# A change to a kernel

A Trainium2 kernel in Tile. Each change is traced through the code before it is run; then its result is given, and at the end why.

## The inputs

From the reference program:

~~~python
D_MODEL = 1024
BATCH = 1
SEQ = 512
DEPTH = 1
CTX_LEN = 256
GRID_W = 64
CHUNK = 64
EPS = 1e-6
GLA_HEADS = 4
GLA_DK = D_MODEL // 2
GLA_DV = D_MODEL
GLA_DK_HEAD = GLA_DK // GLA_HEADS
GLA_DV_HEAD = GLA_DV // GLA_HEADS
GLA_RANK = 16
GLA_TAU = 16.0
MLSTM_HEADS = 4
MLSTM_DK = D_MODEL // 2
MLSTM_DV = D_MODEL
MLSTM_DK_HEAD = MLSTM_DK // MLSTM_HEADS
MLSTM_DV_HEAD = MLSTM_DV // MLSTM_HEADS
MLSTM_CONV = 3
D_FF = -(-8 * D_MODEL // (3 * 256)) * 256
IN_SIZES = (GLA_DK, GLA_DK, GLA_DV, GLA_DV, 2 * GLA_RANK,
            MLSTM_DK, MLSTM_DK, MLSTM_DV, MLSTM_DV, 4 * MLSTM_HEADS,
            2 * D_MODEL)
N_IN = sum(IN_SIZES)
kernel_name = 'hybrid_gla_mlstm_prefix_dit_block'
_first_inputs = setup_inputs
_narrow_inputs = setup_inputs
~~~

The reference program's inputs, by name, type and shape:

~~~text
x: float32 [1, 512, 1024]
c: float32 [1, 1024]
ctx: float32 [1, 256, 1024]
c_ctx: float32 [1024]
w_ada: float32 [1, 1024, 6144]
b_ada: float32 [1, 6144]
norm1_g: float32 [1, 1024]
w_in: float32 [1, 1024, 8240]
gla_w_up: float32 [1, 2, 16, 512]
gla_b_dec: float32 [1, 2, 512]
gla_norm_g: float32 [1, 1024]
mlstm_conv_w: float32 [1, 3, 1024]
mlstm_conv_b: float32 [1, 1024]
mlstm_b_gate: float32 [1, 4, 4]
mlstm_norm_g: float32 [1, 1024]
w_br_gla: float32 [1, 1024, 1024]
w_br_mlstm: float32 [1, 1024, 1024]
w_out: float32 [1, 1024, 1024]
norm2_g: float32 [1, 1024]
w_ffn_in: float32 [1, 1024, 5632]
w_ffn_out: float32 [1, 2816, 1024]
final_g: float32 [1024]
~~~

## The kernel

This version passes the check below. Parts that the changes do not touch are left out, as marked.

~~~python
from contextlib import ExitStack
import numpy as np
import concourse.bass as bass
import concourse.tile as tile
from concourse import mybir
from concourse._compat import with_exitstack
F32 = mybir.dt.float32
F32R = mybir.dt.float32r
I32 = mybir.dt.int32
AF = mybir.ActivationFunctionType
ALU = mybir.AluOpType
PSUM = bass.MemoryType.PSUM
P = 128
D = 1024
SEQ = 512
CTX = 256
TOK = CTX + SEQ
NK = D // P
GRID_W = 64
ROWS = SEQ // GRID_W
CH = 128
NCH = TOK // CH
H = 4
DKH = 128
DVH = 256
TAU = 16.0
NFF = 22
EPS = 1e-6
BIG = 1e30
QSCALE = DKH ** -0.5
BLK = 1032
NRAW, NHI, NLO = 3, 4, 4
R_P3 = 0.6
W2A, W2B, M2 = 3, 2, (4, 1, 1, 0)
LOADS = """
    a10 a11 a30 c1 a12 c0 a13 a33 a32 a31 a20 w0 a21 a01 w1 x0 a22 x1 x2 a00 x3 a23 a02 a03
"""
WHOLE = "00 02 03 10 11 12 13 21 22 30 31 32"
ORDER = """
# ... lines 40 to 45 left out
TCARGS = dict(schedule_with_timeline_sim=True)
EW = NCH * (CH + 1)
V_BADA = 0
V_N1 = 48
V_N2 = 56
V_FIN = 64
V_GN = 72
V_MN = 80
V_CW = 88
V_CB = 112
V_BDEC = 120
V_BI = 128
V_BF = 129
NV = 130
@with_exitstack
def block_kernel(ctx: ExitStack, tc: tile.TileContext, a, out):
    nc = tc.nc
    vec, act, pool, pe, sync = nc.vector, nc.scalar, nc.gpsimd, nc.tensor, nc.sync
    cst = ctx.enter_context(tc.tile_pool(name="cst", bufs=1))
    wp = ctx.enter_context(tc.tile_pool(name="wp", bufs=1))
    bp = ctx.enter_context(tc.tile_pool(name="bp", bufs=1))
    sp = ctx.enter_context(tc.tile_pool(name="sp", bufs=1))
    pp = ctx.enter_context(tc.tile_pool(name="pp", bufs=1, space=PSUM))
    def blk(name, dt=F32):
        return bp.tile([P, BLK], dt, name=name, tag="blk", bufs=29)
    def mid(name):
        return bp.tile([P, EW], F32, name=name, tag="mid", bufs=8)
    def tmp(name, dt=F32):
        return bp.tile([P, 516], dt, name=name, tag="tmp", bufs=7)
    def psm(name):
        return pp.tile([P, 512], F32, name=name, tag="mm", bufs=4)
    def psx(name):
        return pp.tile([P, 512], F32, name=name, tag="mx", bufs=4)
    def small(name, n, bufs=2):
        return sp.tile([P, n], F32, name=name, tag=name, bufs=bufs)
    def vc(i, n=1):
        return vcol[:, i:i + n]
    def interleave(main, fill, rate=1.0):
        due, more = 0.0, True
        for _ in main:
            due += rate
            while more and due >= 1.0:
                due -= 1.0
                more = next(fill, StopIteration) is not StopIteration
        drain(fill)
    def chain(*gens):
        for g in gens:
            yield from g
    def drain(*gens):
        for g in gens:
            for _ in g:
                pass
    ones = cst.tile([P, P], F32, name="ones")
# ... lines 99 to 101 left out
    cc = cst.tile([P, NK, 2], F32, name="cc")
# ... lines 103 to 106 left out
    for n in LOADS.split():
# ... lines 108 to 112 left out
        elif n[0] == "w":
            raw = wp.tile([P, NK, P], F32, name="wraw", tag="wraw", bufs=NRAW)
# ... lines 115 to 121 left out
    vcol = cst.tile([P, NV], F32, name="vcol")
    act.dma_start(vcol, a["vec"])
    ident = cst.tile([P, P], F32, name="ident")
# ... lines 125 to 129 left out
    sel = cst.tile([P, 8], F32R, name="sel")
    def xk(k):
        return xb[k // 2][:, (k % 2) * 512:(k % 2) * 512 + 512]
    def ck(k):
        return cb[k // 4][:, (k % 4) * 256:(k % 4) * 256 + 256]
    silc = cst.tile([P, NK, 4], F32, name="silc")
# ... lines 136 to 138 left out
    epsc = cst.tile([P, 1], F32, name="epsc")
    vec.memset(epsc, EPS)
    halfd = cst.tile([P, P], F32, name="halfd")
    vec.memset(halfd, -0.5 / D)
    def rsqrt(v, n, nm):
        y = small("rs_y" + nm, n)
        t = small("rs_t" + nm, n)
        vec.tensor_scalar(y.bitcast(I32), v.bitcast(I32), 1, None, op0=ALU.logical_shift_right)
        vec.tensor_scalar(y.bitcast(I32), y.bitcast(I32), -1, 0x5F3759DF, op0=ALU.mult, op1=ALU.add)
        for _ in range(3):
            vec.tensor_tensor(t, y, y, op=ALU.mult)
            vec.scalar_tensor_tensor(t, t, -0.5, v, op0=ALU.mult, op1=ALU.mult)
            vec.scalar_tensor_tensor(y, t, 1.5, y, op0=ALU.add, op1=ALU.mult)
        return y
    def sumsq_step(acc, ap, k, eng=vec):
        sq = tmp("sq")[:, :ap.shape[1]] if k else acc
        act.activation(sq, ap, AF.Square)
        if k:
            eng.tensor_tensor(acc, acc, sq, op=ALU.add)
    def part_sum(*parts):
        ps = psx("st")[:, :parts[0].shape[1]]
        for i, t in enumerate(parts):
            pe.matmul(ps, lhsT=halfd, rhs=t, start=i == 0, stop=i == len(parts) - 1)
        return ps
    def inv_seed(y, ps):
        act.activation(y, ps, AF.Abs_reciprocal_sqrt, scale=-2.0, bias=epsc)
    def inv_newton(y, ps):
        t = tmp("rn")[:, :y.shape[1]]
        vec.scalar_tensor_tensor(t, ps, -0.5 * EPS, y, op0=ALU.add, op1=ALU.mult)
        vec.tensor_tensor(t, t, y, op=ALU.mult)
        vec.scalar_tensor_tensor(y, t, 1.5, y, op0=ALU.add, op1=ALU.mult)
    def inv_rms(ps):
        y = tmp("ry")[:, :ps.shape[1]]
        inv_seed(y, ps)
        inv_newton(y, ps)
        return y
    def split(hi, lo, src):
        act.copy(hi, src)
        vec.tensor_tensor(lo, src, hi.bitcast(F32), op=ALU.subtract)
    def wload(src, shape=(P, NK, P)):
        raw = wp.tile(list(shape), F32, name="wraw", tag="wraw", bufs=NRAW)
        sync.dma_start(raw[:, :src.shape[1]], src)
        return raw, src.shape[1]
    def wsplit(raw, n):
        hi = wp.tile(list(raw.shape), F32R, name="whi", tag="whi", bufs=NHI)
        lo = wp.tile(list(raw.shape), F32R, name="wlo", tag="wlo", bufs=NLO)
        split(hi[:, :n], lo[:, :n], raw[:, :n])
        return hi, lo
    def wtile(src, shape=(P, NK, P)):
        return wsplit(*wload(src, shape))
    def wtile_blk(src):
        def v3(name, dt):
            return blk(name, dt)[:, :1024].rearrange("p (k c) -> p k c", c=src.shape[2])
        raw = v3("wraw", F32)
        sync.dma_start(raw, src)
        hi, lo = v3("whb", F32R), v3("wlb", F32R)
        split(hi, lo, raw)
        return hi, lo
    def mm3(ps, wh, wl, xh, xl, first, last):
        pe.matmul(ps, lhsT=wh, rhs=xh, start=first, stop=False)
        pe.matmul(ps, lhsT=wh, rhs=xl, start=False, stop=False)
        pe.matmul(ps, lhsT=wl, rhs=xh, start=False, stop=last)
    s4 = cst.tile([P, NK, 2, 2], F32, name="s4")
    scr = cst.tile([P, NK, 4], F32R, name="scr")
# ... lines 203 to 208 left out
    def uh(k, s=slice(0, 512)):
        return ub[k][:, s]
    def ul(k, s=slice(0, 512)):
        return ub[k][:, slice(s.start + 512, s.stop + 512)]
    def uch(k, s=slice(0, 256)):
        o = (k % 2) * 512
        return ucb[k // 2][:, slice(o + s.start, o + s.stop)]
    def ucl(k, s=slice(0, 256)):
        o = (k % 2) * 512 + 256
        return ucb[k // 2][:, slice(o + s.start, o + s.stop)]
    ps_lr, ps_lrc = psm("ps_lr"), psm("ps_lrc")
    ps_k0, ps_k0c = psm("ps_k0"), psm("ps_k0c")
    lrg = [wp.tile([P, NK, P], F32R, name="whi", tag="whi", bufs=NHI),
           wp.tile([P, NK, P], F32R, name="wlo", tag="wlo", bufs=NLO)]
    gk0 = [wp.tile([P, NK, P], F32R, name="whi", tag="whi", bufs=NHI),
           wp.tile([P, NK, P], F32R, name="wlo", tag="wlo", bufs=NLO)]
    st_ = {}
    lats, ctxs = ([st[1] for st in map(str, ORDER.split()) if st[0] == c and st[1:].isdigit()] for c in "gh")
    def mod_args(op, k):
        if op[0] == "u":
            return uh(k), ul(k), xk(k), bcx, s4[:, k, 1, 0:1], s4[:, k, 0, 0:1]
        return uch(k), ucl(k), ck(k), bcc, s4[:, k, 1, 1:2], s4[:, k, 0, 1:2]
    def g0(ps1, ps2, n, h, l, k, f, e):
        mm3(ps1[:96, :n], lrg[0][:, k, :96], lrg[1][:, k, :96], h, l, f, e)
        mm3(ps2[:, :n], gk0[0][:, k, :], gk0[1][:, k, :], h, l, f, e)
    def step(name):
# ... lines 235 to 267 left out
        elif op == "H":
            g, c = divmod(i, 10)
            hi = [bp.tile([P, EW], F32R, name="ahi", tag="mid", bufs=8)[:, :512] for _ in range(2)]
# ... lines 271 to 273 left out
        elif op == "L":
# ... lines 275 to 277 left out
            lo = wp.tile([P, NK, P], F32R, name="alo", tag=tag, bufs=n).rearrange("p k c -> p (k c)")
# ... lines 279 to 302 left out
        elif op == "S":
            pt = st_.pop(f"T{i}")
            for q in range(2):
                vec.tensor_tensor(s4[:, 2 * i:2 * i + 2, q, :],
                                  pt[:, 4 * q:4 * q + 4].rearrange("p (k n) -> p k n", k=2),
                                  vc(V_BADA + 8 * q + 2 * i, 2).unsqueeze(2).to_broadcast([P, 2, 2]), op=ALU.add)
            vec.scalar_tensor_tensor(s4[:, 2 * i:2 * i + 2, 1, :], s4[:, 2 * i:2 * i + 2, 1, :], 1.0,
                                     vc(V_N1 + 2 * i, 2).unsqueeze(2).to_broadcast([P, 2, 2]),
                                     op0=ALU.add, op1=ALU.mult)
        elif op in ("ut", "ct"):
# ... lines 313 to 315 left out
        elif op in ("uh", "ch"):
            hi, lo, src, bc, scale, shift = mod_args(op, i)
            act.activation(hi, st_[f"{op[0]}t{i}"], AF.Identity, bias=shift)
        elif op in ("ul", "cl"):
            hi, lo, src, bc, scale, shift = mod_args(op, i)
# ... lines 321 to 333 left out
    rmask = cst.tile([P, EW], F32, name="rmask")
    sync.dma_start(rmask, a["rmask"])
    act.copy(sel, selw)
    def proj(w, ps, lat=True):
        for k in range(NK):
            if lat:
                mm3(ps, w[0][:, k, :], w[1][:, k, :], uh(k), ul(k), k == 0, k == NK - 1)
            else:
                mm3(ps[:, :256], w[0][:, k, :], w[1][:, k, :], uch(k), ucl(k), k == 0, k == NK - 1)
    def v_loads(wsrc, gq):
        return [wtile(wsrc[gq, i], (P, 2, 512)) for i in range(4)]
    def v_alloc(aug, nm):
        w_ = 257 if aug else 256
        vb = [blk(f"v{nm}{i}") for i in range(3)]
        return [vb[c // 2][:, (c % 2) * 2 * w_:(c % 2 + 1) * 2 * w_].rearrange("p (h d) -> p h d", d=w_)
                for c in range(NCH)]
# ... lines 350 to 395 left out
    e64 = cst.tile([P, 8, NCH], F32, name="e64")
    gl = cst.tile([P, 8, NCH], F32, name="gl")
    et, qd, kd = {}, {}, {}
    def gla_decay(h):
# ... lines 400 to 404 left out
        for dh in dhs:
            e = mid(f"E{dh}")
            ev = e.rearrange("p (c t) -> p c t", t=CH + 1)
            et[dh] = (e, ev)
            bcol = vc(V_BDEC + dh)
            for t, c0, c1 in tzv[dh]:
                n = (c1 - c0) * CH
# ... lines 412 to 471 left out
    def cbc(ap, n=NCH):
        return ap.unsqueeze(2).to_broadcast([ap.shape[0], n, CH])
    def row(dh):
        return (dh // 4) * 32 + dh
    CHAIN = ((0, 1, 2, 3, 4, 5), (1, 0, 5, 4, 3, 2))
    rrb = blk("rrb", F32R)
    gcol = cst.tile([P, NCH, 8], F32, name="gcol")
    wkc = cst.tile([P, NCH, 8], F32, name="wkc")
    emq = cst.tile([P, 4, 8], F32, name="emq")
    decb = cst.tile([P, 8, NCH], F32, name="decb")
    mcb = cst.tile([P, 8, NCH], F32, name="mcb")
    c6 = cst.tile([64, 6, NCH], F32, name="c6")
    def rev(ap):
        return ap[:, ::-1]
    def mlstm_rows():
        R = slice(0, 64)
# ... lines 488 to 526 left out
        vec.tensor_tensor(gla, gm, mc, op=ALU.max)
        vec.tensor_tensor(dec, mc, gla, op=ALU.subtract)
        vec.tensor_tensor(gv, gv, cbc(mc), op=ALU.max)
# ... lines 530 to 546 left out
        def rows8(pv, o):
            for d in range(2):
                yield pv[:, :, o + 36 * d:o + 36 * d + 4], slice(4 * d, 4 * d + 4)
# ... lines 550 to 573 left out
    def head_norm(ssq, op, nm):
        v = small("hv", 8)
        vec.tensor_scalar(v, ssq, 1.0 / DVH, EPS, op0=ALU.mult, op1=ALU.add)
        r = rsqrt(v, 8, "h")
        for i in range(8):
            o = op[i // 4][:, (i % 4) * DVH:(i % 4 + 1) * DVH]
            vec.tensor_scalar(o, o, r[:, i:i + 1], None, op0=ALU.mult)
    def gla_mix(h0, gv, go):
        hs_ = (h0, h0 + 1)
        am, T = {}, {}
        for h in hs_:
            a2 = blk(f"a2_{h}")
            for d in range(2):
# ... lines 587 to 593 left out
                s3 = s.rearrange("p (c t) -> p c t", t=CH)
                pool.affine_select(s3, s3, [[0, 4], [sgn, CH]], ALU.is_ge, 0.0, base=0, channel_multiplier=-sgn)
                vec.tensor_tensor(qd[dh], qd[dh], cbc(gl[:, dh, 1 + d:5 + d], 4), op=ALU.mult)
            am[h] = a2[:, 0:512]
# ... lines 598 to 627 left out
        for t in range(4):
# ... lines 629 to 636 left out
            for x in range(2):
                jk = tmp("jk")[:, :DVH]
                act.activation(jk, og[:, x * DVH:(x + 1) * DVH], AF.Square, accum_out=ssq[:, 2 * t + x:2 * t + x + 1])
            yield
        head_norm(ssq, go, "g")
        yield
    mq, mk = {}, {}
    def conv(pads, n, j, dst, scale):
        w = [vc(V_CW + i * 8 + j) for i in range(3)]
        t = tmp("cvt")[:, :n]
        vec.tensor_scalar(t, pads[:, 1:n + 1], w[1], vc(V_CB + j), op0=ALU.mult, op1=ALU.add)
        vec.scalar_tensor_tensor(t, pads[:, 0:n], w[0], t, op0=ALU.mult, op1=ALU.add)
        vec.scalar_tensor_tensor(t, pads[:, 2:n + 2], w[2], t, op0=ALU.mult, op1=ALU.add)
        act.activation(dst, t, AF.Sigmoid)
        vec.scalar_tensor_tensor(dst, t, scale, dst, op0=ALU.mult, op1=ALU.mult)
    def pad_copy(ps, n):
        pd = tmp("pd")
        vec.tensor_scalar(pd[:, 0:n + 2:n + 1], ps[:, 0:2], 0.0, 0.0, op0=ALU.min, op1=ALU.max)
        act.copy(pd[:, 1:n + 1], ps[:, :n])
        return pd
    def mlstm_qk(h):
        mk[h] = mid(f"mk{h}")[:, :TOK]
        w = wtile(a["wmqk"][4 + h])
        ps = psm("ps_mk")
        proj(w, ps)
        conv(pad_copy(ps, 512), 512, 4 + h, mk[h][:, CTX:TOK], QSCALE)
        yield
        ps = psm("ps_mkc")
        proj(w, ps, False)
        conv(pad_copy(ps, 256), 256, 4 + h, mk[h][:, 0:CTX], QSCALE)
        yield
        if h % 2 == 0:
            mq["b"] = blk(f"mq{h}")
        mq[h] = mq["b"][:, (h % 2) * 512:(h % 2) * 512 + 512]
        w = wtile(a["wmqk"][h])
        ps = psm("ps_mq")
        proj(w, ps)
        conv(pad_copy(ps, 512), 512, h, mq[h], 1.0)
        yield
    def mlstm_mix(h0, mv, mo):
        hs_ = (h0, h0 + 1)
        pm, qs = {}, {}
        for h in hs_:
            pss = psx("ps_S")
            for t in range(4):
                pe.matmul(pss[:, t * CH:(t + 1) * CH], lhsT=mk[h][:, CTX + t * CH:CTX + (t + 1) * CH],
                          rhs=mq[h][:, t * CH:(t + 1) * CH], start=True, stop=True)
            pmb = blk(f"pm{h}")
            qsb = blk(f"qs{h}")
            for d in range(2):
                dh = d * 4 + h
                one = sel[:, dh:dh + 1].to_broadcast([P, P])
                psd = psx("ps_D")
                pe.matmul(psd, lhsT=one, rhs=rrb[:, :SEQ], start=True, stop=True)
                pm[dh] = pmb[:, d * 512:(d + 1) * 512]
                qs[dh] = qsb[:, d * 512:(d + 1) * 512]
                for t in range(4):
                    s = slice(t * CH, (t + 1) * CH)
                    vec.tensor_scalar(pm[dh][:, s], psd[:, s], gcol[:, 2 + t, dh:dh + 1], 0.0, op0=ALU.add, op1=ALU.min)
                act.activation(pm[dh], pm[dh], AF.Exp)
                sgn = 1 if d == 0 else -1
                p3_ = pm[dh].rearrange("p (c t) -> p c t", t=CH)
                pool.affine_select(p3_, p3_, [[0, 4], [sgn, CH]], ALU.is_ge, 0.0, base=0, channel_multiplier=-sgn)
                for t in range(4):
                    s = slice(t * CH, (t + 1) * CH)
                    act.activation(qs[dh][:, s], psd[:, s], AF.Exp, bias=mcb[:, dh, 2 + t:3 + t])
                vec.tensor_tensor(pm[dh], pss, pm[dh], op=ALU.mult)
                vec.tensor_tensor(qs[dh], qs[dh], mq[h], op=ALU.mult)
                yield
        kw = {}
        def keys(cs, dirs):
            ps = psx("ps_mkT")
            for x in range(4):
                h, c = h0 + x // 2, cs[x % 2]
                pe.transpose(ps[:, x * P:(x + 1) * P], mk[h][:, c * CH:(c + 1) * CH], ident)
            for dd in dirs:
                t = tmp("kw")
                for x in range(2):
                    d = dd if dd is not None else x
                    dst = t[:, :512].rearrange("p (h c t) -> p h c t", h=2, t=P)[:, :, x]
                    src = ps.rearrange("p (h c t) -> p h c t", h=2, t=P)[:, :, x]
                    wk = wkc[:, cs[x], 4 * d + h0:4 * d + h0 + 2]
                    vec.tensor_tensor(dst, src, wk.unsqueeze(2).to_broadcast([P, 2, P]), op=ALU.mult)
                    for h in hs_:
                        o = (h - h0) * 256 + x * P
                        kw[(4 * d + h, cs[x])] = t[:, o:o + P]
        ssq = small("ssq", 8)
        prev, seen = {}, set()
        for i in range(5):
            if i == 0:
                keys((0, 1), (0, 1))
            elif i == 2:
                keys((2, 5), (None,))
            elif i == 3:
                keys((3, 4), (0, 1))
            cn = [mid(f"cn{h}_{i}") for h in hs_]
            for x in range(4):
                h, d = h0 + x // 2, x % 2
                dh, c = 4 * d + h, CHAIN[d][i]
                ps = psx("ps_mU")
                pe.matmul(ps[:, :257], lhsT=kw[(dh, c)], rhs=mv[c][:, h - h0, :], start=True, stop=True)
                cur = cn[x // 2][:, d * 257:d * 257 + 257]
                if i == 0:
                    act.copy(cur, ps[:, :257])
                else:
                    vec.scalar_tensor_tensor(cur, prev[dh], decb[:, dh, c:c + 1], ps[:, :257],
                                             op0=ALU.mult, op1=ALU.add)
                prev[dh] = cur
            yield
            if i == 0:
                continue
            for x in range(4):
                h, d = h0 + x // 2, x % 2
                dh, t = 4 * d + h, CHAIN[d][i + 1] - 2
                s = slice(t * CH, (t + 1) * CH)
                ps = psx("ps_h")
                pe.matmul(ps[:, :257], lhsT=pm[dh][:, s], rhs=mv[2 + t][:, h - h0, :], start=True, stop=False)
                pe.matmul(ps[:, :257], lhsT=qs[dh][:, s], rhs=prev[dh], start=False, stop=True)
                dn = small("dn", 2, 4)
                vec.scalar_tensor_tensor(dn[:, 0:1], ps[:, 256:257], -1.0, emq[:, t, dh:dh + 1],
                                         op0=ALU.mult, op1=ALU.max)
                vec.tensor_tensor(dn[:, 0:1], ps[:, 256:257], dn[:, 0:1], op=ALU.max)
                vec.reciprocal(dn[:, 1:2], dn[:, 0:1])
                o = (t % 2) * 512 + (h - h0) * DVH
                o = mo[t // 2][:, o:o + DVH]
                if (h, t) not in seen:
                    seen.add((h, t))
                    act.activation(o, ps[:, :DVH], AF.Copy, scale=dn[:, 1:2])
                else:
                    vec.scalar_tensor_tensor(o, ps[:, :DVH], dn[:, 1:2], o, op0=ALU.mult, op1=ALU.add)
                    jk = tmp("jk")[:, :DVH]
                    q_ = 2 * t + h - h0
                    act.activation(jk, o, AF.Square, accum_out=ssq[:, q_:q_ + 1])
            yield
        head_norm(ssq, mo, "m")
        yield
    def rowmaj(ap):
        return ap.rearrange("p (c r) -> p r c", r=ROWS)
    def r3(ap):
        return ap.rearrange("p (r c) -> p r c", c=GRID_W)
    def gate(wsrc, func, dst, perm):
        w = wtile(wsrc)
        ps = psm("ps_g")
        proj(w, ps)
        if perm:
            act.activation(r3(dst), rowmaj(ps), func)
        else:
            act.activation(dst, ps, func)
    def halves(n, nm):
        bl_ = [blk(f"{nm}{i}") for i in range((n + 1) // 2)]
        return [bl_[i // 2][:, (i % 2) * 512:(i % 2) * 512 + 512] for i in range(n)]
    def to_feat(o_pairs, gate_, v0, nm):
        ys = []
        drain(feat_gen(o_pairs, gate_, v0, nm, ys))
        return ys
    def feat_gen(o_pairs, gate_, v0, nm, ys):
        for j in range(8):
            ps = psx("ps_t" + nm)
            for t in range(4):
                o = (t % 2) * 512 + (j % 4) * P
                pe.transpose(ps[:, t * P:(t + 1) * P], o_pairs[j // 4][t // 2][:, o:o + P], ident)
            y = tmp("yf")[:, :512]
            vec.scalar_tensor_tensor(y, ps, vc(v0 + j), gate_[j], op0=ALU.mult, op1=ALU.mult)
            yb_ = blk(f"y{nm}{j}", F32R)
            split(yb_[:, 0:512], yb_[:, 512:1024], y)
            ys.append((yb_[:, 0:512], yb_[:, 512:1024]))
            yield
    ws = v_loads(a["wgv"], 0)
    gv = v_alloc(False, "g0")
    interleave(chain(gla_decay(0), gate_rows(), gla_decay(1)),
               v_proj(ws, gv, False, lambda: gq.update({0: wtile_blk(a["wgq"][0])})))
    drain(gla_qk(0), gla_qk(1))
    go = [[blk(f"go{p_}{i}") for i in range(2)] for p_ in range(1)]
    interleave(gla_mix(0, gv, go[0]), chain(gla_decay(2), gla_qk(2), gla_decay(3), gla_qk(3)))
    ws = v_loads(a["wgv"], 1)
    gv = v_alloc(False, "g1")
    go.append([])
    vp, rows, mix = v_proj(ws, gv, False), mlstm_rows(), gla_mix(2, gv, go[1])
    for _ in range(NCH - 1):
        next(vp)
        next(rows, None)
    for _ in range(2):
        next(mix)
    drain(vp, rows)
    ucm = []
    for k in range(NK):
        t = blk(f"ucm{k}", F32R)
        for i, cp in enumerate((act.copy if k % 3 else vec.tensor_copy, vec.tensor_copy)):
            s = slice(512 * i, 512 * i + 512)
            cp(t[:, s].rearrange("p (c r) -> p c r", r=ROWS),
               ub[k][:, s].bitcast(F32).rearrange("p (r c) -> p c r", c=GRID_W))
        ucm.append(t)
    ub[:] = ucm
    go[1] += [blk(f"go1{i}") for i in range(2)]
    interleave(mix, chain(mlstm_qk(0), mlstm_qk(1)))
    ws = v_loads(a["wmv"], 0)
    mv = v_alloc(True, "m0")
    drain(v_proj(ws, mv, True))
    mo = [[blk(f"mo0{i}") for i in range(2)]]
    interleave(mlstm_mix(0, mv, mo[0]), chain(mlstm_qk(2), mlstm_qk(3)))
    ws = v_loads(a["wmv"], 1)
    mv = v_alloc(True, "m1")
    drain(v_proj(ws, mv, True))
    mo.append([blk(f"mo1{i}") for i in range(2)])
    p3 = halves(8, "p3_")
    def p3_gen():
        for j in range(8):
            gate(a["wp3"][j], AF.Silu, p3[j], True)
            yield
    interleave(mlstm_mix(2, mv, mo[1]), p3_gen(), R_P3)
    yg = to_feat(go, p3, V_GN, "g")
    crow = blk("crow")[:, :D]
    sync.dma_start(crow, a["crow"].partition_broadcast(P))
    act.activation(crow, crow, AF.Silu)
    ada = cst.tile([P, 32], F32, name="ada")
    def ada_rows():
        for j in range(32):
            wr = blk("wr")[:, :D]
            sync.dma_start(wr, a["wada_b"][:, j, :])
            pool.tensor_tensor(wr, wr, crow, op=ALU.mult)
            act.activation(wr, wr, AF.Identity, accum_out=ada[:, j:j + 1])
            yield
    def mm_tile(w, ps, ys, s=slice(0, 512)):
        for k in range(NK):
            mm3(ps, w[0][:, k, :], w[1][:, k, :], ys[k][0][:, s], ys[k][1][:, s], k == 0, k == NK - 1)
    ya = halves(8, "ya_")
    def branch_a():
        for j in range(8):
            gate(a["wp10"][j], AF.Sigmoid, ya[j], True)
            w = wtile(a["wbg"][j])
            ps = psm("ps_br")
            mm_tile(w, ps, yg)
            vec.tensor_tensor(ya[j], ps, ya[j], op=ALU.mult)
            yield
    def prod(ps, w, x, first):
        if len(x) == 2:
            x = [[z[:, k * 256:k * 256 + 256] for z in x] for k in range(4)]
        for k in range(4):
            c = slice(k * P, k * P + P)
            for i, (y, z) in enumerate(((0, 0), (0, 1), (1, 0))):
                pe.matmul(ps[:, :256], lhsT=w[y][:, c], rhs=x[k][z], start=first and k + i == 0,
                          stop=k == 3 and i == 2, skip_group_check=not first)
    def flat(t):
        return t.rearrange("p k c -> p (k c)")
    class Pair:
        def __init__(self, src, j):
            self.j = j
            self.raw = [flat(wload(src[2 * j + i])[0]) for i in range(2)]
            self.b11, self.b21 = self.raw[0][:, :512], self.raw[0][:, 512:]
            self.b12, self.b22 = self.raw[1][:, :512], self.raw[1][:, 512:]
            self.g = {}
        def sums(self):
            self.t21, self.t34 = blk("t21")[:, :1024], blk("t34")[:, :1024]
            self.t2, self.t1 = self.t21[:, :512], self.t21[:, 512:]
            self.t3, self.t4 = self.t34[:, :512], self.t34[:, 512:]
        def t(self, n):
            o, p_, q_ = {1: (self.t1, self.b11, self.b12), 2: (self.t2, self.t1, self.b22),
                         3: (self.t3, self.b12, self.b22), 4: (self.t4, self.t2, self.b21)}[n]
            vec.tensor_tensor(o, p_, q_, op=ALU.add)
        def hi(self, n, early=False):
            if n == 4:
                g4 = blk("g4", F32R)
                h, l, src = (g4[:, :512],), (g4[:, 512:1024],), (self.b22,)
            elif early:
                src = {1: lambda: (self.b11, self.b21), 2: lambda: (self.t2, self.t1)}[n]()
                h, l = ([bp.tile([P, EW], F32R, name=f"e{n}", tag="mid", bufs=8)[:, :512] for _ in range(2)]
                        for _ in range(2))
            else:
                src = ({1: lambda: self.raw[0], 2: lambda: self.t21, 3: lambda: self.t34}[n](),)
                h = (flat(wp.tile([P, NK, P], F32R, name=f"g{n}h", tag="whi", bufs=NHI)),)
                l = (flat(wp.tile([P, NK, P], F32R, name=f"g{n}l", tag="wlo", bufs=NLO)),)
            self.g[n] = (h, l, src)
            for x, y in zip(h, src):
                act.copy(x, y)
        def lo(self, n):
            for h, l, src in zip(*self.g[n]):
                vec.tensor_tensor(l, src, h.bitcast(F32), op=ALU.subtract)
        def half(self, n, i=0):
            if len(self.g[n][0]) > 1 or n == 4:
                return self.g[n][0][i], self.g[n][1][i]
            return self.g[n][0][0][:, 512 * i:512 * i + 512], self.g[n][1][0][:, 512 * i:512 * i + 512]
    MAN = {mybir.EngineType.PE, mybir.EngineType.DVE, mybir.EngineType.Activation}
    A, B = slice(0, 256), slice(256, 512)
    gs = {}
    su = {}
    def s_gen():
        def part(k, s):
            return ub[k][:, :1024].bitcast(F32).rearrange("p (h t) -> p h t", h=2)[:, :, s]
        units = []
        for i in range(8):
            t = bp.tile([P, EW], F32R, name="su", tag="mid", bufs=8)
            units += [t[:, 256 * n:256 * n + 256] for n in range(3)]
        f, f3 = blk("sf")[:, :1024], blk("sf3")[:, :1024]
        gs[3] = f3
        def diff(o, x, y):
            d = tmp("sd")[:, :512].rearrange("p (h t) -> p h t", h=2)
            vec.tensor_tensor(d, x, y, op=ALU.subtract)
            vec.tensor_tensor(o, d[:, 0], d[:, 1], op=ALU.add)
        def halve(n):
            su[n] = [(units.pop(0), units.pop(0)) for _ in range(4)]
            for k in range(4):
                act.copy(su[n][k][0], f[:, 256 * k:256 * k + 256])
                vec.tensor_tensor(su[n][k][1], f[:, 256 * k:256 * k + 256], su[n][k][0].bitcast(F32), op=ALU.subtract)
        for k in range(4):
            diff(f[:, 256 * k:256 * k + 256], part(k, B), part(k + 4, B))
            yield
        halve(1)
        yield
        for k in range(4):
            diff(f3[:, 256 * k:256 * k + 256], part(k, A), part(k, B))
            yield
        for n, o, op in ((2, 0, ALU.subtract), (5, 4, ALU.add)):
            for k in range(4):
                for h in range(2):
                    c = f[:, 256 * k:256 * k + 256]
                    vec.tensor_tensor(c, c, part(k + o, A)[:, h], op=op)
                yield
            halve(n)
            yield
    def s3_split():
        su[3] = [(ub[k][:, 256:512], ub[k][:, 768:1024]) for k in range(4)]
        for k in range(4):
            c = gs[3][:, 256 * k:256 * k + 256]
            act.copy(su[3][k][0], c)
            vec.tensor_tensor(su[3][k][1], c, su[3][k][0].bitcast(F32), op=ALU.subtract)
    def gate_slot(w, nx, late, o0, o1):
        U11, U12, U22 = ([(ub[k][:, s], ub[k][:, slice(s.start + 512, s.stop + 512)]) for k in range(k0, k0 + 4)]
                         for k0, s in ((0, A), (4, A), (4, B)))
        X, Y, Z = psm("ps_X"), psm("ps_Y"), psx("ps_Z")
        e1, e2, cc = tmp("e1"), tmp("e2"), tmp("cc")
        p1, u2, q5, u3 = e1[:, :256], e1[:, 256:512], e2[:, :256], e2[:, 256:512]
        prod(X, w.half(1), U11, True)
        late()
        act.copy(p1, X[:, :256])
        if nx:
            nx.sums()
            nx.t(1)
            nx.t(3)
            nx.t(2)
            nx.hi(1)
            nx.t(4)
        prod(Y, w.half(1, 1), U12, True)
        vec.tensor_tensor(p1, Y[:, :256], p1, op=ALU.add)
        if nx:
            nx.lo(1)
            nx.hi(2)
        prod(X, w.half(2), su[2], False)
        act.copy(u2, X[:, :256])
        act.activation(o0[:, A], p1, AF.Sigmoid)
        if nx:
            nx.hi(4)
            nx.lo(2)
        prod(Z, w.half(2, 1), su[1], True)
        act.copy(q5, Z[:, :256])
        if nx:
            nx.hi(3)
            nx.lo(4)
        prod(X, w.half(3), su[3], False)
        act.copy(u3, X[:, :256])
        if nx:
            nx.lo(3)
        vec.tensor_tensor(cc[:, B], q5, u3, op=ALU.subtract)
        prod(Z, w.half(4), su[5], False)
        vec.tensor_tensor(cc[:, A], Z[:, :256], u2, op=ALU.subtract)
        prod(X, w.half(3, 1), U22, False)
        def end():
            act.activation(o0[:, B], X[:, :256], AF.Sigmoid)
            act.activation(o1, cc[:, :512], AF.Sigmoid)
        return end
    interleave(branch_a(), chain(ada_rows(), s_gen()), 6.5)
    vec.tensor_tensor(ada, ada, vc(V_BADA + 16, 32), op=ALU.add)
    g1c, sh2c, sc2c, g2c = (ada[:, 8 * i:8 * i + 8] for i in range(4))
    a2c = cst.tile([P, 8], F32, name="a2c")
    vec.scalar_tensor_tensor(a2c, sc2c, 1.0, vc(V_N2, 8), op0=ALU.add, op1=ALU.mult)
    p8, pbs, ym = [], [], []
    feat = feat_gen(mo, p8, V_MN, "m", ym)
    s3_split()
    w = Pair(a["wp8"], 0)
    w.sums()
    for n in (1, 3, 2, 4):
        w.t(n)
    for n in (1, 2, 3, 4):
        w.hi(n)
        w.lo(n)
    with tc.manual_schedule(engines=MAN):
        late = lambda: None
        for j in range(8):
            t = blk(f"gt{j}")
            o = [t[:, 0:512], t[:, 512:1024]]
            (p8 if j < 4 else pbs).extend(o)
            nx = None
            if j < 7:
                nx = Pair(a["wp8"], j + 1) if j < 3 else Pair(a["wp10"], j + 1)
            late = gate_slot(w, nx, late, *o)
            if 4 < j < 7:
                next(feat)
                next(feat)
            w = nx
        late()
    drain(feat)
    yb = []
    for j in range(8):
        pb = pbs[j]
        w = wtile(a["wbm"][j])
        ps = psm("ps_br")
        mm_tile(w, ps, ym)
        vec.tensor_tensor(pb, ps, pb, op=ALU.mult)
        y = tmp("yf")[:, :512]
        vec.tensor_tensor(r3(y), rowmaj(pb), r3(ya[j]), op=ALU.add)
        t = blk(f"yb{j}", F32R)
        split(t[:, 0:512], t[:, 512:1024], y)
        yb.append((t[:, 0:512], t[:, 512:1024]))
    x1, x1t = [], []
    for i in range(4):
        t = blk(f"x1_{i}")
        x1t.append(t)
        sync.dma_start(t[:, :1024], a["x"][:, 2 * i:2 * i + 2, :])
        x1 += [t[:, 0:512], t[:, 512:1024]]
    def resid(ps, j, s, gcol_):
        vec.scalar_tensor_tensor(x1[j][:, s], ps, gcol_[:, j:j + 1], x1[j][:, s], op0=ALU.mult, op1=ALU.add)
    ww = [wtile_blk(a["wo"][j]) for j in range(4, 8)]
    for j in range(4):
        w = wtile(a["wo"][j])
        ps = psm("ps_wo")
        mm_tile(w, ps, yb)
        resid(ps, j, slice(0, 512), g1c)
    wff = [wtile(a["wfi"][i]) for i in range(4)]
    hf = []
    def h_alloc(j):
        if j < 14:
            if j % 2 == 0:
                st_["hb"] = blk(f"hf{j}")
            hf.append(st_["hb"][:, (j % 2) * 512:(j % 2) * 512 + 512])
        else:
            hf.append(mid(f"hf{j}")[:, :512])
    def wo_half(j, s, acc, k0=0, k1=NK, ps=None):
        ps = ps if ps is not None else psm("ps_wo")
        for k in range(k0, k1):
            mm3(ps[:, :256], ww[j - 4][0][:, k, :], ww[j - 4][1][:, k, :], yb[k][0][:, s], yb[k][1][:, s],
                k == 0, k == NK - 1)
        if k1 == NK:
            resid(ps[:, :256], j, s, g1c)
            sq = tmp("sq")[:, :256]
            act.activation(sq, x1[j][:, s], AF.Square)
            if j < 7:
                vec.tensor_tensor(acc, acc, sq, op=ALU.add)
            return sq
        return ps
    uf, a_hi, a_lo = [], [], []
    def mod2(h, bc):
        s = (A, B)[h]
        due = []
        def lo():
            i_, c_ = due.pop(0)
            vec.tensor_tensor(a_lo[i_][:, c_], uf[i_][:, c_], a_hi[i_][:, c_].bitcast(F32), op=ALU.subtract)
        for k in range(NK):
            i, c = 2 * h + k // 4, slice((k % 4) * 256, (k % 4) * 256 + 256)
            if k % 4 == 0:
                uf.append(blk(f"uf{i}"))
                a_hi.append(blk(f"ah{i}", F32R))
                a_lo.append(blk(f"al{i}", F32R))
            vec.scalar_tensor_tensor(uf[i][:, c], x1[k][:, s], a2c[:, k:k + 1], bc, op0=ALU.mult, op1=ALU.mult)
            act.activation(uf[i][:, c], uf[i][:, c], AF.Identity, bias=sh2c[:, k:k + 1])
            if k in (4, 6):
                lo()
            if k % 2:
                c = slice((k % 4 - 1) * 256, (k % 4 + 1) * 256)
                act.copy(a_hi[i][:, c], uf[i][:, c])
                due.append((i, c))
            yield
        lo()
        lo()
        yield
    def steps(g, n):
        for _ in range(n):
            next(g, None)
    def ff_k(pss, ts, k, h):
        i, c = 2 * h + k // 4, slice((k % 4) * 256, (k % 4) * 256 + 256)
        for ps, w in zip(pss, ts):
            mm3(ps[:, :256], w[0][:, k, :], w[1][:, k, :], a_hi[i][:, c], a_lo[i][:, c], k == 0, k == NK - 1)
    def swiglu_half(pa, pb, j, s):
        sl = tmp("sl")[:, s]
        act.activation(sl, pa, AF.Silu)
        vec.tensor_tensor(hf[j][:, s], sl, pb, op=ALU.mult)
    sb = {}
    def s_sum(n):
        a11, a12, a21, a22 = (u[:, :1024] for u in uf)
        o, p_, q_, op = {1: (a22, a21, a22, ALU.subtract), 3: (a21, a11, a21, ALU.subtract),
                         2: (a11, a22, a11, ALU.subtract), 5: (a12, a12, a11, ALU.add)}[n]
        vec.tensor_tensor(o, p_, q_, op=op)
        sb[n] = (o, blk(f"s{n}h", F32R)[:, :1024], blk(f"s{n}l", F32R)[:, :1024])
    def s_hi(n):
        act.copy(sb[n][1], sb[n][0])
    def s_lo(n):
        vec.tensor_tensor(sb[n][2], sb[n][0], sb[n][1].bitcast(F32), op=ALU.subtract)
    def pair_slot(w, nx, late, first=False):
        j = w.j
        h_alloc(j)
        X, Y, Z = psm("ps_X"), psm("ps_Y"), psx("ps_Z")
        e1, e2, sl, cc = tmp("e1"), tmp("e2"), tmp("sl"), tmp("cc")
        p1, u2, q5, u3 = e1[:, :256], e1[:, 256:512], e2[:, :256], e2[:, 256:512]
        prod(X, w.half(1), A11, True)
        if not first:
            late()
        act.copy(p1, X[:, :256])
        if nx:
            nx.sums()
            nx.t(1)
            nx.t(3)
            nx.t(2)
            if not first:
                nx.hi(1)
            nx.t(4)
        prod(Y, w.half(1, 1), A12, True)
        vec.tensor_tensor(p1, Y[:, :256], p1, op=ALU.add)
        if nx and not first:
            nx.lo(1)
            nx.hi(2)
        prod(X, w.half(2), sb[2][1:], False)
        act.copy(u2, X[:, :256])
        if not first:
            act.activation(sl[:, A], p1, AF.Silu)
        if nx and not first:
            nx.hi(4)
            nx.lo(2)
        prod(Z, w.half(2, 1), sb[1][1:], True)
        act.copy(q5, Z[:, :256])
        if nx and not first:
            nx.hi(3)
            nx.lo(4)
        prod(X, w.half(3), sb[3][1:], False)
        act.copy(u3, X[:, :256])
        if first:
            nx.hi(1)
            act.activation(sl[:, A], p1, AF.Silu)
            late()
            nx.hi(2)
            nx.lo(1)
            nx.hi(4)
            nx.hi(3)
            nx.lo(2)
            nx.lo(4)
        if nx:
            nx.lo(3)
        vec.tensor_tensor(cc[:, B], q5, u3, op=ALU.subtract)
        prod(Z, w.half(4), sb[5][1:], False)
        vec.tensor_tensor(cc[:, A], Z[:, :256], u2, op=ALU.subtract)
        prod(X, w.half(3, 1), A22, False)
        def end():
            act.activation(sl[:, B], X[:, :256], AF.Silu)
            vec.tensor_tensor(hf[j], sl[:, :512], cc[:, :512], op=ALU.mult)
        return end
    accs = [tmp(f"acc2{i}")[:, :256] for i in range(2)]
    for i, s in enumerate((A, B)):
        for j in range(4):
            sumsq_step(accs[i], x1[j][:, s], j)
    with tc.manual_schedule(engines=MAN):
        act.activation(junk, ones[:, 0:1], AF.Abs_reciprocal_sqrt)
        for j in range(4, 8):
            last = wo_half(j, A, accs[0])
        ps = wo_half(4, B, accs[1], 0, W2A)
        m = mod2(0, inv_rms(part_sum(accs[0], last)))
        steps(m, M2[0])
        wo_half(4, B, accs[1], W2A, NK, ps)
        steps(m, M2[1])
        wo_half(5, B, accs[1])
        steps(m, M2[2])
        wo_half(6, B, accs[1])
        steps(m, M2[3])
        w2 = Pair(a["wfi"], 2)
        w2.sums()
        w2.t(1)
        w2.hi(1, True)
        w2.t(2)
        last = wo_half(7, B, accs[1])
        drain(m)
        w2.hi(2, True)
        w2.t(3)
        w2.t(4)
        pss = [pf("ps_f") for pf in (psm, psm, psx, psx)]
        for k in range(W2B):
            ff_k(pss, wff, k, 0)
        m = mod2(1, inv_rms(part_sum(accs[1], last)))
        act.activation(junk, ones[:, 0:1], AF.Silu)
        for k in range(W2B, NK):
            ff_k(pss, wff, k, 0)
        drain(m)
        A11, A12, A22 = ((a_hi[i], a_lo[i]) for i in (0, 1, 3))
        h_alloc(0)
        h_alloc(1)
        s_sum(1)
        s_sum(3)
        for j in range(2):
            swiglu_half(pss[2 * j][:, :256], pss[2 * j + 1][:, :256], j, A)
        pss = [psx("ps_f") for _ in range(2)]
        for k in range(NK):
            ff_k(pss, wff[:2], k, 1)
        s_hi(1)
        s_sum(2)
        s_hi(2)
        s_hi(3)
        w2.lo(1)
        w2.lo(2)
        s_lo(1)
        w2.hi(4)
        w2.hi(3)
        s_sum(5)
        s_lo(2)
        s_hi(5)
        s_lo(3)
        swiglu_half(pss[0][:, :256], pss[1][:, :256], 0, B)
        pss = [psm("ps_f") for _ in range(2)]
        for k in range(NK):
# ... lines 1250 to 1253 left out
        def late():
            swiglu_half(pss[0][:, :256], pss[1][:, :256], 1, B)
        w = w2
        for j in range(2, NFF):
            nx = Pair(a["wfi"], j + 1) if j + 1 < NFF else None
            late = pair_slot(w, nx, late, j == 2)
            w = nx
        late()
    hs = []
    for j in range(NFF):
        t = blk(f"h{j}", F32R)
        act.copy(t[:, :512], hf[j])
        (pool if j % 4 == 3 else vec).tensor_tensor(t[:, 512:1024], hf[j], t[:, :512].bitcast(F32), op=ALU.subtract)
        hs.append((t[:, :512], t[:, 512:1024]))
    def ffn_out(ps, ws, s):
        for k in range(NFF):
            w = ws[k // 8]
            mm3(ps, w[0][:, k % 8, :], w[1][:, k % 8, :], hs[k][0][:, s], hs[k][1][:, s], k == 0, k == NFF - 1)
    acc3 = blk("acc3")[:, :512]
    for j in range(8):
        ws = [wtile(a["wfo"][j, :, k0:k0 + n, :]) for k0, n in ((0, 8), (8, 8), (16, 6))]
        if j < 7:
            ps = psm("ps_fo")
            ffn_out(ps, ws, slice(0, 512))
            resid(ps, j, slice(0, 512), g2c)
            sq = blk("sq3")[:, :512] if j else acc3
            act.activation(sq, x1[j], AF.Square)
            if j:
                vec.tensor_tensor(acc3, acc3, sq, op=ALU.add)
            vec.tensor_scalar(x1[j], x1[j], vc(V_FIN + j), None, op0=ALU.mult)
    def fo7(ps, s, k0, k1):
        for k in range(k0, k1):
            w = ws[k // 8]
            mm3(ps[:, :256], w[0][:, k % 8, :], w[1][:, k % 8, :], hs[k][0][:, s], hs[k][1][:, s], k == 0, k == NFF - 1)
        if k1 == NFF:
            resid(ps[:, :256], 7, s, g2c)
            last = blk("sq3")[:, :256]
            act.activation(last, x1[7][:, s], AF.Square)
            return last
    def fin(s, bc):
        for n, (k0, k1) in enumerate(((0, 2), (2, 4), (4, 6), (6, 8))):
            o = x1t[k0 // 2][:, :1024].rearrange("p (k t) -> p k t", k=2)[:, k0 % 2:(k1 - 1) % 2 + 1, s]
            if k1 < 8:
                vec.tensor_tensor(o, o, bc.unsqueeze(1).to_broadcast([P, k1 - k0, 256]), op=ALU.mult)
            else:
                vec.tensor_tensor(o[:, 0], o[:, 0], bc, op=ALU.mult)
                vec.scalar_tensor_tensor(o[:, 1], o[:, 1], vc(V_FIN + 7), bc, op0=ALU.mult, op1=ALU.mult)
            (sync if n % 2 else act).dma_start(out[:, k0:k1, s], o)
    with tc.manual_schedule(engines=MAN):
# ... lines 1303 to 1312 left out
def _layout(x, c, ctx, c_ctx, w_ada, b_ada, norm1_g, w_in, gla_w_up, gla_b_dec, gla_norm_g,
# ... lines 1314 to 1316 left out
    def feat(v):
        return np.asarray(v).reshape(-1, P).T
    def tiles(w):
        k, n = w.shape
        return np.ascontiguousarray(w.reshape(k // P, P, n // P, P).transpose(2, 1, 0, 3))
    def vpieces(w):
        return np.ascontiguousarray(w.reshape(4, 2, P, 2, 512).transpose(3, 0, 2, 1, 4))
# ... lines 1324 to 1328 left out
    r["cc"] = np.ascontiguousarray(np.stack([feat(np.asarray(c)[0]), feat(c_ctx)], axis=-1))
    r["crow"] = np.ascontiguousarray(np.asarray(c)[0])
    wa = w_ada[:, :2048].reshape(NK, P, 2, 4, 256)
    r["wada_a"] = np.ascontiguousarray(wa.transpose(3, 1, 0, 2, 4)).reshape(4, P, NK, 512)
# ... lines 1333 to 1344 left out
    r["wmv"] = vpieces(w_in[:, 4128:5152])
    r["wp8"] = tiles(w_in[:, 5152:6176])
    r["wp10"] = tiles(w_in[:, 6192:8240])
    wup = np.zeros((3, 2, 16, 2, 4, P), f)
# ... lines 1349 to 1357 left out
    v = np.zeros((P, NV), f)
    v[:, V_BADA:V_BADA + 48] = feat(np.asarray(b_ada)[0])
    v[:, V_N1:V_N1 + 8] = feat(np.asarray(norm1_g)[0])
    v[:, V_N2:V_N2 + 8] = feat(np.asarray(norm2_g)[0])
    v[:, V_FIN:V_FIN + 8] = feat(final_g)
    v[:, V_GN:V_GN + 8] = feat(np.asarray(gla_norm_g)[0])
# ... lines 1364 to 1388 left out
def kernel(**inputs):
# ... lines 1390 to 1394 left out
    for name, v in lay.items():
        arrays[f"in_{name}"] = v
        aps[name] = nc.dram_tensor(f"in_{name}", v.shape, mybir.dt.from_np(v.dtype), kind="ExternalInput").ap()
    out = nc.dram_tensor("out_0", (P, NK, SEQ), F32, kind="ExternalOutput").ap()
# ... lines 1399 to 1404 left out
~~~

## The check

Each version is built for the chip and then run in the instruction-level simulator with its race detector on. The run must end, and the outputs must be finite and agree with the reference within bounds. A version can fail by a data race, a semaphore race, a deadlock, NaN or inf, wrong values, a read of memory that it has not written, or a refusal by the build. The simulator fills memory that was never written with NaN and refuses most reads of bytes that still belong to an earlier tile. Tile gives a tile its slot at its first write; tiles of one tag take their slots in the order in which the code first writes them, while other ready work may be reordered; a deadlock over slots is found when the kernel is built. The race detector takes semaphore waits and drains, with what follows from them, as order. Queue order serves between TensorE's matmuls and transposes, except in the row-tile case below; on another engine it does not order a compute instruction's write after an earlier compute instruction's read, whatever the distance. It also counts as data races, when nothing orders them, two engines on one PSUM bank and 32-partition quadrant, reads included; two matmuls from different row tiles of one tiling mode into one bank and quadrant; and two Pool instructions in which different Q7 cores both read or both write the same 16 partitions, the cores being counted from each operand's start partition. A wait on an engine's compute instruction covers its earlier compute instructions. Most reads of SBUF or PSUM bytes last written under another tensor's name are refused, padding included.

## Change 1, to the kernel above

~~~diff
--- before.py
+++ after.py
@@ -853,8 +853,7 @@
         for j in range(32):
             wr = blk("wr")[:, :D]
             sync.dma_start(wr, a["wada_b"][:, j, :])
-            pool.tensor_tensor(wr, wr, crow, op=ALU.mult)
-            act.activation(wr, wr, AF.Identity, accum_out=ada[:, j:j + 1])
+            vec.scalar_tensor_tensor(wr, wr, 1.0, crow, op0=ALU.mult, op1=ALU.mult, accum_out=ada[:, j:j + 1])
             yield
     def mm_tile(w, ps, ys, s=slice(0, 512)):
         for k in range(NK):
@@ -1003,19 +1002,27 @@
             act.activation(o0[:, B], X[:, :256], AF.Sigmoid)
             act.activation(o1, cc[:, :512], AF.Sigmoid)
         return end
-    interleave(branch_a(), chain(ada_rows(), s_gen()), 6.5)
-    vec.tensor_tensor(ada, ada, vc(V_BADA + 16, 32), op=ALU.add)
-    g1c, sh2c, sc2c, g2c = (ada[:, 8 * i:8 * i + 8] for i in range(4))
-    a2c = cst.tile([P, 8], F32, name="a2c")
-    vec.scalar_tensor_tensor(a2c, sc2c, 1.0, vc(V_N2, 8), op0=ALU.add, op1=ALU.mult)
+    rows = ada_rows()
+    first = Pair(a["wp8"], 0)
+    def first_prep():
+        first.sums()
+        for n in (1, 3, 2, 4):
+            first.t(n)
+            yield
+        for n in (1, 2, 4):
+            first.hi(n)
+            first.lo(n)
+            yield
+    def some(g, n):
+        for _ in range(n):
+            next(g)
+            yield
+    interleave(branch_a(), chain(s_gen(), some(rows, 16), first_prep()), 5.5)
     p8, pbs, ym = [], [], []
     feat = feat_gen(mo, p8, V_MN, "m", ym)
     s3_split()
-    w = Pair(a["wp8"], 0)
-    w.sums()
-    for n in (1, 3, 2, 4):
-        w.t(n)
-    for n in (1, 2, 3, 4):
+    w = first
+    for n in (3,):
         w.hi(n)
         w.lo(n)
     with tc.manual_schedule(engines=MAN):
@@ -1038,6 +1045,7 @@
     for j in range(8):
         pb = pbs[j]
         w = wtile(a["wbm"][j])
+        drain(some(rows, 2))
         ps = psm("ps_br")
         mm_tile(w, ps, ym)
         vec.tensor_tensor(pb, ps, pb, op=ALU.mult)
@@ -1046,6 +1054,10 @@
         t = blk(f"yb{j}", F32R)
         split(t[:, 0:512], t[:, 512:1024], y)
         yb.append((t[:, 0:512], t[:, 512:1024]))
+    vec.tensor_tensor(ada, ada, vc(V_BADA + 16, 32), op=ALU.add)
+    g1c, sh2c, sc2c, g2c = (ada[:, 8 * i:8 * i + 8] for i in range(4))
+    a2c = cst.tile([P, 8], F32, name="a2c")
+    vec.scalar_tensor_tensor(a2c, sc2c, 1.0, vc(V_N2, 8), op0=ALU.add, op1=ALU.mult)
     x1, x1t = [], []
     for i in range(4):
         t = blk(f"x1_{i}")
~~~

### Trace

1. The diff, hunk by hunk.
 - `ada_rows`: the Pool multiply and the ScalarE accumulate become one `vec.scalar_tensor_tensor(wr, wr, 1.0, crow, ..., accum_out=ada[:, j:j + 1])`. It touches tag `blk` and tile `ada`.
 - Before `branch_a`: `rows = ada_rows()` and `first = Pair(a["wp8"], 0)` (two `wraw` slots). New generators are `first_prep` and `some`. The fill order becomes `s_gen`, 16 rows, `first_prep`, at rate 5.5.
 - After it: `w = first`, and only `hi(3)`/`lo(3)` remain.
 - `wbm` loop: `drain(some(rows, 2))` on each trip.
 - After that loop: the `ada` bias add, `g1c...g2c` and `a2c`.

2. Is the new vector operation legal and the same in value? `wr` and `crow` are [128, 1024] F32 in SBUF, and `ada[:, j:j+1]` is [128, 1] in SBUF. Both inputs start at partition 0, so the Vector hazard on inputs in different quadrants, which the Trainium skill describes, is absent. The output equals in0 element for element. `(wr*1.0)*crow`, summed, gives the value that the Identity pass accumulated, apart from summation order. The Trainium skill speaks of vector operations that also write out their accumulator, but it does not name the reduction for this instruction. The printed kernel uses `accum_out` only on ScalarE. A plain sum is the natural reading; a small doubt remains.

3. Do the generators run out? `ada_rows` has 32 yields. `some(rows, 16)` takes 16, and eight trips of `some(rows, 2)` take 16 more. The 32nd `next` still meets a yield, so no StopIteration arises inside `some`. Columns 0 to 31 are all written before the moved `vec.tensor_tensor(ada, ada, ...)`. The old `rows` generator was used up by `drain(vp, rows)`.

4. Does anything read the moved names early? `g1c` is read in `resid`, first at `wo`. `sh2c` and `a2c` are read in `mod2`, and `g2c` in the `wfo` loop. All follow the new definition. `gate_slot` and `feat_gen` use neither.

5. The interleave by hand. `s_gen` has 4+1+4+5+5 = 19 steps, the rows 16, `first_prep` 4+3 = 7, in all 42. Trip 1 runs 5 fill steps, trip 2 brings 11, trip 7 brings floor(38.5) = 38, trip 8 may reach 44. `sums`, `t(1)`, `t(3)` and `t(2)` are therefore steps 36 to 38, in trip 7. `t(4)` and the `hi`/`lo` calls come in trip 8, after the last `branch_a` matmuls. Nothing of the fill is left over.

6. `wraw`, three slots. `first` loads two raws before `branch_a`, whose `wtile` calls then share the third. Each such raw is released by its own `split`, which needs only `whi`/`wlo` slots freed by matmuls. No read of `first.raw` is needed to release the third. In slot 0, `Pair(a["wp8"], 1)` needs two raws; `first`'s are last read by `lo(1)`, `t(...)` and `lo(4)`, all earlier. The cycle does not exist.

7. `whi`/`wlo`, four each. `first.hi(1)` and `hi(2)` are written after the `wbg` tile of j=7, then `hi(3)`. Three are held, as before, because n=4 lives in `blk`. The order 1, 2, 4, 3 leaves the order 1, 2, 3 within these tags.

8. `blk`, 29 slots, during `branch_a`. Live are `ub` 8, `yg` 8, `mo` 4, `ya` 4 and `crow` 1 = 25. With `sf` and `sf3` that is 27. `sf` is last read by `halve(5)` at step 19. Step 20 adds `wr`: up to 3 fit with 26 others. At steps 36 and 37, 26 held plus `t21` and `t34` make 28 once the last row is read. `g4` makes 29 even if `yg` were not yet free, and in code order `yg` is by then read for the last time. It fits.

9. `blk` in the manual block, where `crow` is now held throughout because rows 16 to 31 still need it. Can the extra slot deadlock?
 - Slot 0: `ub` 8, `mo` 4, `ya` 4, `crow` 1 = 17. `first.g4`, then `t21`, `t34`, `gt0` and the next `g4` make 22. `sf3` was last read in `s3_split`.
 - Slot 5: 17 + gt0..4 (5) + g4 + `t21`, `t34` + gt5 + next g4 = 27. Afterwards `lo(2)` and `lo(3)` free `t21`/`t34` and `prod(Z, w.half(4), ...)` frees one g4, leaving 24. Two feat steps add two `ym` (26); gt0, whose halves are `p8[0]` and `p8[1]`, is freed: 25.
 - Slot 6: 25 + `t21` + `t34` + gt6 + g4 of pair 7 = 29. This is exactly the limit.
 - Feat steps 2 and 3 come after `nx.lo(3)` and the last read of g4(6): 26 + 2 = 28. They free gt1 and both `mo[0]` tiles: 25. Slot 7 adds gt7: 26.

10. The 29 in slot 6 deserves a recheck of its releases. gt0's last reader is the vector operation of feat step 1, issued in slot 5. `t21` and `t34` of pair 6 were last read by `lo(2)` and `lo(3)` in slot 5. g4(5) was last read by PE in slot 5. All stand before `nx.hi(4)` in code order, and none waits on g4(7), so the write finds a slot. Other `blk` users (`rrb`, `mq`, `mv`, `pm`, `qs`, `go`, `p3`) have their last reads before `branch_a`. Hidden tiles in the left-out lines have no printed reader this late.

11. `blk` afterwards. `drain(feat)` adds four `ym` once the last gates free `ub`. In the `wbm` loop, `ym` 8, `ya` 4, `crow` 1, gt4..7 4, `yb` up to 8 and a `wr` make at most 26 with one row live, 27 with two. `crow` is then free before `x1` (4) and `ww`.

12. `mid`: `su` uses eight tiles of three 256-wide units, 24 units for `halve` 1, 2 and 5. Starting sooner, they need the `mid` tiles of `mlstm_mix`, all last read before `branch_a`. `tmp` in `diff` is short-lived.

13. Ordering of data: `s_gen` and `branch_a` both only read `ub`; `s3_split` writes it afterwards, and the tracked dependencies supply the waits. The DMA into `wr`, the vector read and the reuse of its slot are tracked too. The removed Pool operation takes no other wait with it. `crow` is written by DMA and Silu before the first row.

14. Weighing. The riskiest access is the first write of pair 7's `g4` in slot 6, the 29th live `blk` tile. It is closed by feat step 1 having released gt0 in slot 5. Next comes the sum meaning of the vector `accum_out`, the one residual doubt. No fault was found, so a pass is expected.

Verdict before the run: it passes the check (chance of passing: 86 in 100).

### Result

The version passed the check.

## Why change 1 passed

A near version read memory that it had not written, or went out of bounds:

~~~text
RuntimeError: Attempt to read data for sbuf tensor ada_3776 (id: 486) accessed memory that's partially uninitialized
~~~

From that version to this one:

~~~diff
--- before.py
+++ after.py
@@ -1019,8 +1019,4 @@
             yield
     interleave(branch_a(), chain(s_gen(), some(rows, 16), first_prep()), 5.5)
-    vec.tensor_tensor(ada, ada, vc(V_BADA + 16, 32), op=ALU.add)
-    g1c, sh2c, sc2c, g2c = (ada[:, 8 * i:8 * i + 8] for i in range(4))
-    a2c = cst.tile([P, 8], F32, name="a2c")
-    vec.scalar_tensor_tensor(a2c, sc2c, 1.0, vc(V_N2, 8), op0=ALU.add, op1=ALU.mult)
     p8, pbs, ym = [], [], []
     feat = feat_gen(mo, p8, V_MN, "m", ym)
@@ -1059,4 +1055,8 @@
         split(t[:, 0:512], t[:, 512:1024], y)
         yb.append((t[:, 0:512], t[:, 512:1024]))
+    vec.tensor_tensor(ada, ada, vc(V_BADA + 16, 32), op=ALU.add)
+    g1c, sh2c, sc2c, g2c = (ada[:, 8 * i:8 * i + 8] for i in range(4))
+    a2c = cst.tile([P, 8], F32, name="a2c")
+    vec.scalar_tensor_tensor(a2c, sc2c, 1.0, vc(V_N2, 8), op0=ALU.add, op1=ALU.mult)
     x1, x1t = [], []
     for i in range(4):
~~~

`ada_rows` is now run in two parts. `some(rows, 16)` writes only columns 0 to 15 of `ada` during `branch_a`; the other 16 columns come from `drain(some(rows, 2))`, two on each of the eight `wbm` trips. The place that could most easily break is therefore the bias add `vec.tensor_tensor(ada, ada, vc(V_BADA + 16, 32), op=ALU.add)`, which reads all 32 columns. Here it stands after that loop, when 16 + 8 × 2 = 32 columns exist, and before the first use of `g1c` in `resid`.

The near version kept the add directly after the `interleave`. There columns 16 to 31, the slices `sc2c` and `g2c`, had no writer yet, and the message names `ada_3776` as "partially uninitialized". That fits this read, though the message does not name the instruction. The two hunks only move the four lines. In the kernel before the change the add could stand after the `interleave`, because `chain(ada_rows(), s_gen())` was drained there, so all 32 rows had run.

The deciding rule, that memory must be written before it is read, comes from the check, and the count comes from the code. The longer life of `crow` also fits: `blk` peaks at 29 of its 29 slots in slot 6.

On a chip. No chip run of this version is shown, and a pass in the simulator leaves that open.

The trace in hindsight. The forecast was right. Step 3 decided it: 16 rows plus eight times two, with "Columns 0 to 31 are all written before the moved" add; step 4 added that no reader of `g1c`, `sh2c`, `a2c` or `g2c` comes earlier. The near run confirms that this order matters. Step 14 ranked the 29th `blk` tile as the riskiest access instead, a smaller margin that also held in this build.

The counts of 42 fill steps, 38 after trip 7, and 29 live `blk` tiles in slot 6 recompute. The pass settles the doubt of step 2: on the vector operation `accum_out` acted as the needed sum in the simulator. Step 10 dismissed hidden tiles in left-out lines without seeing them.

To carry over. When a generator that fills a tile column by column is split over two places, count the columns written at each point and check that every whole-tile read stands after the last part.
